# A change to a kernel

A Trainium2 kernel in raw Bass. Each change is traced through the code before it is run; then its result is given, and at the end why.

## The inputs

From the reference program:

~~~python
D_MODEL = 1024
BATCH = 1
SEQ = 256
DEPTH = 2
N_A = DEPTH // 2
N_B = DEPTH - N_A
CONV_W = 3
N_HEADS = 8
HEAD_DIM = D_MODEL // N_HEADS
BLOCK = 256
TOPK = 3
Q_CHUNK = 32
ROT_DIM = HEAD_DIM // 4
ROPE_THETA = 500000.0
MEM_LEN = 256
MEM_HEADS = 4
MEM_HEAD_DIM = D_MODEL // MEM_HEADS
D_FF = ((8 * D_MODEL + 3 * 256 - 1) // (3 * 256)) * 256
EPS = 1e-6
DEPTH_2 = 1
DN_HEADS = 8
DN_HEAD_DIM = 128
DN_WIDTH = DN_HEADS * DN_HEAD_DIM
CONV_K = 5
CHUNK = 64
MLA_HEADS = 8
Q_LORA = 512
KV_LORA = 256
NOPE_DIM = 128
ROPE_DIM = 64
V_DIM = 128
QK_DIM = NOPE_DIM + ROPE_DIM
MLA_WIDTH = MLA_HEADS * V_DIM
ROPE_THETA_2 = 10000.0
Q_BLOCK = 128
N_EXPERTS = 16
CAPACITY_FACTOR = 2
D_EXPERT = 1024
N_BRANCHES = 2
N_MOD = 6
IN_SPLITS = (3 * DN_WIDTH,
             DN_WIDTH,
             2 * DN_HEADS,
             2 * DN_HEADS,
             Q_LORA,
             KV_LORA,
             ROPE_DIM,
             N_BRANCHES * D_MODEL)
N_IN = sum(IN_SPLITS)
def setup_inputs(seed=0):
    out = dict(first_inputs(seed))
    for name, value in second_inputs(seed + 1).items():
        if name != "x":
            out[name + "_2"] = value
    return out
def setup_inputs(seed=0):
    import zlib
    import numpy as np
    out = dict(_drawn_inputs(seed))
    spreads = {}
    factors = {'norm_mem': 8.0,
     'norm_memkv': 8.0,
     'norm_ffn': 3.278,
     'norm_final': 2.714,
     'kv_norm': 8.0,
     'b_mod_2': 4.165,
     'g_mix_2': 5.612,
     'a_log_2': 2.745,
     'dn_o_gain_2': 8.0,
     'q_gain_2': 8.0,
     'w_uq_2': 3.131,
     'kv_gain_2': 8.0,
     'g_ffn_2': 5.005}
    for name, (base, spread) in spreads.items():
        noise = np.random.default_rng([zlib.crc32(name.encode()), seed]).standard_normal(out[name].shape)
        drawn = base * np.exp(spread * noise) if base else spread * noise
        out[name] = __import__('jax').numpy.asarray(drawn.astype(out[name].dtype))
    for name, factor in factors.items():
        out[name] = (out[name] * factor).astype(out[name].dtype)
    return out
~~~

## The kernel

This version passes the check below. Parts that the changes do not touch are left out, as marked.

~~~python
import math
import concourse.bass as bass
import numpy as np
from concourse import mybir
ALU = mybir.AluOpType
ACT = mybir.ActivationFunctionType
F32 = mybir.dt.float32
F32R = mybir.dt.float32r
I32 = mybir.dt.int32
AX_X = mybir.AxisListType.X
P = 128
EPS = 1e-6
# ... lines 13 to 16 left out
BANK = 512
SEQ = 256
D = 1024
KT = D // P
# ... lines 21 to 25 left out
CONV1 = 3
# ... lines 27 to 42 left out
    def do(self, fn, *after):
        self.n += 1
        def run(e):
            for sem, value in after:
                e.wait_ge(sem, value)
            fn(e).then_inc(self.sem, 1)
        self.ops.append(run)
        return (self.sem, self.n)
# ... lines 51 to 64 left out
def build(nc, A, out):
    sbuf_at = {}
    top = [0]
    def place(name, shape, dt, offset=None):
# ... lines 69 to 73 left out
        return nc.alloc_sbuf_tensor_at(name, list(shape), dt, offset=BASE + offset)
    BASE = (nc.sbuf_base + 63) // 64 * 64
    S = {n: nc.alloc_semaphore(n) for n in (
        "pe_done", "act_done", "dve_done", "pool_done", "sp_done",
        "pe_chain", "act_chain", "dve_chain", "pool_chain",
        "hi_ready", "lo_ready", "chunk_used", "act_evac", "dve_evac")}
# ... lines 80 to 86 left out
    G = bank[:4]
# ... lines 88 to 123 left out
    bank_free = [[] for _ in range(4)]
# ... lines 125 to 191 left out
    def gemm(n, source, pe_chunk, act_chunk=None, dve_chunk=None, ready=(), act_ready=(),
# ... lines 193 to 203 left out
        free = [list(bank_free[(b0 + c) % RING]) for c in range(RING)]
        for c in range(max(0, n - RING), n):
            bank_free[(b0 + c) % RING] = [(evac, e0 + c + 1)]
# ... lines 207 to 285 left out
    def tm_chunk(bh, bl, width=256, kts=KT):
        def chunk(e, c, u, slot):
            for t in range(TT):
                dst = G[u][:, t * width:(t + 1) * width]
                for k in range(kts):
                    if t == 0:
                        wait_tile(e, k)
                    xs = slice(t * P, (t + 1) * P)
                    w0, w1 = whi[slot][:, k * width:(k + 1) * width], wlo[slot][:, k * width:(k + 1) * width]
                    e.matmul(dst, bh[:, k, xs], w0, start=(k == 0), stop=False)
                    e.matmul(dst, bh[:, k, xs], w1, start=False, stop=False)
                    ins = e.matmul(dst, bl[:, k, xs], w0, start=False, stop=(k == kts - 1))
# ... lines 298 to 351 left out
    t = pool.do(lambda e: e.memset(eps[:, :], EPS))
    t_eps = pool.do(lambda e: e.memset(eps[:, 0:1], 128 * EPS), t)
# ... lines 354 to 368 left out
    act.do(lambda e: e.activation(small[:, 160:161], neg_half[:, 0:1], ACT.Square), t_nh)
# ... lines 370 to 377 left out
    def rstd_rows(src, ready, width, half=None, by_act=False):
# ... lines 379 to 381 left out
        a_ = dve.do(lambda e: e.tensor_tensor_reduce(
            out=xn[:, 0, 0:width], in0=src[:, 0, :], in1=src[:, 0, :], scale=1.0, scalar=0.0,
            op0=ALU.mult, op1=ALU.add, accum_out=ss[:, 0:1]), *ready)
        b_ = act.do(lambda e: e.activation(xn[:, 1, 0:width], src[:, 1, :], ACT.Square,
                                           accum_out=ss[:, 1:2]), *(half or ready))
        t = dve.do(lambda e: e.tensor_scalar(rs, ss, 1.0 / width, EPS, ALU.mult, ALU.add), a_, b_)
# ... lines 388 to 397 left out
    def norm_rows(src, ready, half=None, by_act=False):
        rs, t = rstd_rows(src, ready, D, half, by_act)
        t0 = dve.do(lambda e: e.tensor_scalar(xn[:, 0, :], src[:, 0, :], rs[:, 0:1], None, ALU.mult), t)
        t1 = act.do(lambda e: e.activation(xn[:, 1, :], src[:, 1, :], ACT.Copy, scale=rs[:, 1:2]), t)
# ... lines 402 to 415 left out
    def split_features(toks, gain, bias, free, also=(), into=None, behind=None, whole=None):
        tls = []
        to_hi, to_lo = into or (h_hi, h_lo)
        for j in range(KT // 2):
            tp = toks[j]
            if bias is None:
                pair = [(2 * j + kk, X[j][:, kk * SEQ:(kk + 1) * SEQ]) for kk in range(2)]
                for k, xj in pair:
                    th = act.do(lambda e, k=k, xj=xj: e.activation(to_hi[:, k, :], xj, ACT.Copy, scale=gain(k)),
# ... lines 425 to 434 left out
            for kk in range(2):
                k = 2 * j + kk
                if j % 2:
                    te = act.do(lambda e, j=j, kk=kk, k=k, xt=xt: e.activation(
                        xt[:, kk, :], X[j][:, kk * SEQ:(kk + 1) * SEQ], ACT.Identity, bias=bias(k), scale=gain(k)), tp, *also, *war)
# ... lines 440 to 455 left out
    def attention(heads, kts, scale, score, v, pbuf, ptbuf, ready, causal=None, free=(), vector=None, beside=None):
        t_soft, t_pt, t_pv = {}, {}, {}
        sc0 = 64
        def scores(h):
            b = h % 2
            w = list(ready) + ([xfree[b]] if xfree[b] else []) + ([t_soft[h - 2]] if h >= 2 else [])
            tok = None
            for t_ in range(TT):
                tok = pe.do(lambda e, h=h, t_=t_, b=b: score(e, h, t_, X[b][:, t_ * SEQ:(t_ + 1) * SEQ]), *w)
                w = []
            return tok
        def softmax(h, ts):
# ... lines 468 to 481 left out
            t = dve.do(lambda e: e.tensor_scalar(nb, mx, -scale, None, ALU.mult), t)
            for t_ in range(TT):
                te = act.do(lambda e, t_=t_: e.activation(
                    p3[:, t_, :], src[:, t_, :], ACT.Exp, bias=nb[:, t_:t_ + 1], scale=scale,
                    accum_out=den[:, t_:t_ + 1]), t, *wfree)
# ... lines 487 to 489 left out
                t2 = dve.do(lambda e, t_=t_: e.tensor_scalar(p3[:, t_, :], p3[:, t_, :], rd[:, t_:t_ + 1],
                                                             None, ALU.mult), t)
            return t2
        def turn(h, tp):
            b = h % 2
            w = [tp] + ([xfree[2]] if xfree[2] else []) + [t_id]
            for m in range(2):
                for t_ in range(TT):
                    tok = pe.do(lambda e, m=m, t_=t_, b=b: e.transpose(
                        X[2][:, m * SEQ + t_ * P:m * SEQ + (t_ + 1) * P],
                        pbuf[b][:, t_, m * P:(m + 1) * P], ident[:, :]), *w)
                    w = []
            t_pt[h] = tok
            w = [t_pv[h - 1]] if h >= 1 else []
            tc = act.do(lambda e: e.activation(ptbuf[:, :, :], X[2][:, :].rearrange("p (m q) -> p m q", m=2),
                                               ACT.Copy), tok, *w)
            xfree[2] = tc
            return tc
        def values(h, tc):
            w = [tc] + ([xfree[3]] if xfree[3] else [])
            for d in range(kts):
                for m in range(2):
                    f0 = (h * kts + d) * P
                    tok = pe.do(lambda e, d=d, m=m, f0=f0: e.matmul(
                        X[3][:, d * SEQ:(d + 1) * SEQ], v[:, m, f0:f0 + P], ptbuf[:, m, :],
                        start=(m == 0), stop=(m == 1)), *w)
                    w = []
            t_pv[h] = tok
            o3 = X[3][:, 0:kts * SEQ].rearrange("p (d q) -> p d q", d=kts)
            th = act.do(lambda e: e.activation(a_hi[:, h * kts:(h + 1) * kts, :], o3, ACT.Copy), tok, *free)
            tl = dve.do(lambda e: e.tensor_tensor(a_lo[:, h * kts:(h + 1) * kts, :], o3,
                                                  a_hi[:, h * kts:(h + 1) * kts, :].bitcast(F32),
                                                  ALU.subtract), th, *free)
            xfree[3] = tl
            return tl
        tls = []
        ts = scores(0)
        tp = softmax(0, ts)
        for h in range(heads):
            if h + 1 < heads:
                ts = scores(h + 1)
            if beside and h == 0 and "first" in beside:
                beside["first"]()
            if vector is not None and h < 4:
                modulate(vector, h)
            tc = turn(h, tp)
            if h + 1 < heads:
                tp = softmax(h + 1, ts)
            if beside and h in beside:
                beside[h]()
            tl = values(h, tc)
            tls += [tl] * kts
        tiles_of[tl] = tls
        xfree[0] = xfree[1] = t_soft[heads - 1]
        return tl
    xn_rope = place("xn_rope", [P, KT, SEQ], F32, offset=sbuf_at["xn"])
    qT = place("qT", [P, KT, SEQ], F32, offset=F0)
    kT = place("kT", [P, KT, SEQ], F32, offset=F0 + 8192)
    vv = place("vv", [P, TT, D], F32, offset=F0 + 16384)
    mem = place("mem", [P, TT, D], F32, offset=F0 + 24640)
    pb0 = place("pb0", [P, TT, SEQ], F32, offset=F0 + 32832)
    pb1 = place("pb1", [P, TT, SEQ], F32, offset=F0 + 34880)
    ptb = place("ptb", [P, 2, SEQ], F32, offset=F0 + 38976)
    ht_f = place("ht_f", [P, 2, 2, SEQ], F32, offset=F0 + 38976)
    bc_flat = place("bc_flat", [P, 2 * KT * SEQ], F32, offset=F0)
    bT = bc_flat[:, 0:KT * SEQ].rearrange("p (k t) -> p k t", k=KT)
    cT = bc_flat[:, KT * SEQ:2 * KT * SEQ].rearrange("p (k t) -> p k t", k=KT)
    PADZ = SEQ + CONV1 - 1
    zT = place("zT", [P, KT, PADZ], F32, offset=F0 + 16384)
    causal = place("causal", [P, TT, SEQ], F32, offset=F0 + 36928)
    silu_g = place("silu_g", [P, 2, SEQ], F32, offset=F0)
    prod_g = place("prod_g", [P, 2, SEQ], F32, offset=F0 + 2048)
    KEEP = F0 + 43072
    MW = D // 4
    cw = place("cw", [P, KT, 64], F32, offset=F0 + 41024)
    csil = place("csil", [P, KT], F32, offset=KEEP + 256)
    mrow = place("mrow", [P, MW], F32, offset=KEEP + 288)
    bcol = place("bcol", [P, 48], F32, offset=KEEP + 1312)
    bpair = place("bpair", [P, 16], F32, offset=KEEP + 1504)
    xgain, xbias = small[:, 140:148], small[:, 148:156]
# ... lines 570 to 575 stand in the diff
        def load(e):
            if n_:
                e.wait_ge(mod_used, 4 * (n_ - 1) + j + 1)
            e.dma_start(side[j][:, :, :], A["w_mod_2"][0].rearrange("(k p) n -> p k n", p=P)
                        [:, 2 * j:2 * j + 2, v_ * D:(v_ + 1) * D]).then_inc(side_in[j], 16)
        return load
    def modulate(v_, j):
        n_ = MOD_ORDER.index(v_)
        free = list(bank_free[3]) + [t_cw] if j == 0 else []
        def run_pe(e):
            for w in free:
                e.wait_ge(*w)
            e.wait_ge(side_in[j], 16 * (n_ + 1))
            for kk in range(2):
                for c in range(4):
                    ins = e.matmul(G[3][32 * c:32 * c + 32, 0:MW], cw[:, 2 * j + kk, 32 - v_:64 - v_],
                                   side[j][:, kk, c * MW:(c + 1) * MW], start=(j == 0 and kk == 0), stop=(j == 3 and kk == 1))
            ins.then_inc(mod_used, 1)
        pe.raw(run_pe)
        if j == 3:
            done = (mod_used, 4 * n_ + 4)
            if n_ == 0:
                t = dve.do(lambda e: e.tensor_copy(mrow[:, :], G[3][:, 0:MW]), done)
            else:
                t = dve.do(lambda e: e.tensor_tensor(mrow[:, :], mrow[:, :], G[3][:, 0:MW], ALU.add), done, t_mod["row"])
            bank_free[3] = [t]
            t_mod["row"] = t
    t_mod = {}
    mem_in = nc.alloc_semaphore("mem_in")
    def load_mem(e):
        e.dma_start(mem[:, :, :], A["mem"][0].rearrange("(t p) d -> p t d", p=P)).then_inc(mem_in, 16)
    t = pool.do(lambda e: e.memset(causal[:, :, :], 0.0))
    for t_ in range(TT):
        t = pool.do(lambda e, t_=t_: e.affine_select(
            out=causal[:, t_, :], in_=causal[:, t_, :], compare_op=ALU.is_ge, fill=-1e30,
            base=t_ * P, pattern=[[-1, SEQ]], channel_multiplier=1), t)
    t_causal = t
    rows = norm_rows(x, [(x_in, 16)])
    first_split(0)
    turned = turn_rows(xn, rows)
    t = pe.do(lambda e: e.transpose(G[3][:, 0:16], vrow[0:16, 0, :], ident[0:16, 0:16]), (mix_in, 16), t_id)
    t_gain = dve.do(lambda e: e.tensor_copy(vcol[:, 0:16], G[3][:, 0:16]), t)
    th = split_features(turned, lambda k: col("norm_mix", k), None, [t_gain])
    first_split(1)
    t = t_swap
    for j in range(2):
        tp_ = pool.do(lambda e, j=j: e.tensor_copy(pos_f[:, j, :], pos_i[:, j, :]), (pos_in, 48))
        t = pool.do(lambda e, j=j: e.tensor_scalar(ang[:, 0, :], pos_f[:, j, :], invf[:, j:j + 1], None, ALU.mult), tp_, t)
        for q, shift in ((0, 0.25), (1, 0.0)):
            t = pool.do(lambda e, s_=shift: e.tensor_scalar(ang[:, 1, :], ang[:, 0, :], 1.0 / TWO_PI, s_, ALU.mult, ALU.add), t)
            t = pool.do(lambda e: e.tensor_scalar(ang[:, 2, :], ang[:, 1, :], ROUND, None, ALU.add), t)
            t = pool.do(lambda e: e.tensor_scalar(ang[:, 1, :], ang[:, 2, :], -ROUND, None, ALU.add), t)
            for part, (a_, b_) in zip((TP1, TP2, TP3), ((0, 2), (2, 3), (3, 2))):
                t = pool.do(lambda e, p_=part, b_=b_: e.tensor_scalar(ang[:, b_, :], ang[:, 1, :], -p_, None, ALU.mult), t)
                t = pool.do(lambda e, a_=a_, b_=b_: e.tensor_tensor(ang[:, b_, :], ang[:, b_, :], ang[:, a_, :], ALU.add), t)
# ... lines 631 to 637 stand in the diff
    gemm(4, cols(W), fm_chunk(h_hi, h_lo), act_chunk=copy_bc(0), ready=[th])
    sp.raw(load_vectors)
    sp.raw(load_mem)
    V0 = X[0]
    pe.do(lambda e: e.transpose(V0[:, 0:V1], vrow[0:V1, 0, :], ident[0:V1, 0:V1]), MISC, (mix_in, 16), t_id, xfree[0])
    pe.do(lambda e: e.transpose(V0[:, 128:128 + 120], vrow[0:120, 1, :], ident[0:120, 0:120]))
    pe.do(lambda e: e.transpose(V0[:, 248:296], vrow[0:48, 2, :], ident[0:48, 0:48]))
    pairs = vpair[:, :].rearrange("r (p h) -> r h p", h=2)
    for h in range(2):
        t = pe.do(lambda e, h=h: e.transpose(V0[:, 296 + 12 * h:308 + 12 * h], pairs[:, h, :], ident[0:12, 0:12]))
    dve.do(lambda e: e.tensor_copy(vcol[:, 16:V1], V0[:, 16:V1]), t)
    dve.do(lambda e: e.tensor_copy(bcol[:, :], V0[:, 248:296]))
    by_pair = V0[:, 296:320].rearrange("p (h j c) -> p j c h", h=2, j=3)
    for j, dst in enumerate((bpair[:, 0:8], bpair[:, 8:16], xgain)):
        dve.do(lambda e, j=j, dst=dst: e.tensor_copy(dst.rearrange("p (c h) -> p c h", h=2), by_pair[:, j, :, :]))
    t_vcol = xfree[0] = dve.do(lambda e: e.tensor_copy(vcol[:, 128:248], V0[:, 128:248]))
    t = act.do(lambda e: e.activation(csil[:, :], vcol[:, vat["c_2"]:vat["c_2"] + KT], ACT.Silu), t_vcol)
    t_cw = dve.do(lambda e: e.tensor_copy(cw[:, :, 32:33], csil[:, :].rearrange("p (k a) -> p k a", a=1)), t, t_cw0)
    mem_rows = norm_rows(mem, [(mem_in, 16), th], by_act=True)
    gemm(4, cols(W, first=D), fm_chunk(h_hi, h_lo), act_chunk=copy_bc(4))
    t_bc = act_evacs()
    def conv_chunk(e, c, u, ch):
        k0 = 2 * c
        z2 = zT[:, k0:k0 + 2, CONV1 - 1:PADZ]
        ch.link(e.tensor_tensor(z2, G[u][:, :].rearrange("p (k t) -> p k t", k=2), cT[:, k0:k0 + 2, :], ALU.mult))
        for w in range(CONV1):
            for k in (k0, k0 + 1):
                y = cT[:, k, :]
                wc = vcol[:, vat["conv_w"] + w * KT + k:vat["conv_w"] + w * KT + k + 1]
                if w == 0:
                    ins = e.tensor_scalar(y, zT[:, k, 0:SEQ], wc, None, ALU.mult)
                else:
                    ins = e.scalar_tensor_tensor(out=y, in0=zT[:, k, w:w + SEQ], scalar=wc, in1=y,
                                                 op0=ALU.mult, op1=ALU.add)
                ch.link_but_one(ins, last=(w, k) == (CONV1 - 1, k0 + 1))
        y2 = cT[:, k0:k0 + 2, :]
        ch.link(e.tensor_tensor(y2, y2, bT[:, k0:k0 + 2, :], ALU.mult))
        ch.link(e.tensor_copy(a_hi[:, k0:k0 + 2, :], y2))
        return e.tensor_tensor(a_lo[:, k0:k0 + 2, :], y2, a_hi[:, k0:k0 + 2, :].bitcast(F32), ALU.subtract)
    h2 = (a_hi[:, 8:16, :], a_lo[:, 8:16, :])
    keys2 = [place("keys2a", [P, 6, SEQ], F32, offset=sbuf_at["a_lo"] + 16 * SEQ * 4),
             place("keys2b", [P, 2, SEQ], F32, offset=sbuf_at["a_hi"] + 16 * SEQ * 4)]
    t_memkv = split_features(turn_rows(xn, mem_rows), lambda k: col("norm_memkv", k), None, [t_vcol], into=h2)
    ev0 = st.evac_v
    gemm(4, cols(W, first=2 * D), fm_chunk(h_hi, h_lo), dve_chunk=conv_chunk, dve_links=9,
         dve_ready=[t_bc, t_z0, t_vcol])
    t_conv_out = dve_evacs()
    tiles_of[t_conv_out] = [(S["dve_evac"], ev0 + k // 2 + 1) for k in range(KT)]
    gemm(4, cols(A["mem_w_kv"][0]), fm_chunk(*h2), act_chunk=copy_fm(kT), ready=[t_memkv], act_ready=[t_conv_out],
         beside={j: mod_load(1, j) for j in range(4)})
    for j, (tab, n_) in enumerate(((rope1, ROT), (rope2, ROPE_2))):
        for q in range(2):
            t_rope = act.do(lambda e, j=j, q=q, tab=tab, n_=n_: e.activation(tab[:, q, :], angles[0:n_, 2 * j + q, :], ACT.Sin), t_ang)
    gemm(4, cols(A["conv_w_out"][0]), tm_chunk(a_hi, a_lo), dve_chunk=add_tm(x), ready=[t_conv_out])
    def mem_attention(l, features, into, key, vector):
        W = A["mem_w_kv"][l]
        x_ready = dve_evacs()
        rows = norm_rows(x, [x_ready])
        gemm(2, cols(W, first=D), tm_chunk(*features), act_chunk=copy_tm(vv), act_ready=[x_ready],
             beside={j: mod_load(4, j) for j in range(2)} if l else None)
        tx = split_features(turn_rows(xn, rows), lambda k: col("norm_mem", 8 * l + k), None, [all_used()], into=into)
        gemm(2, cols(W, first=D + 512), tm_chunk(*features), act_chunk=copy_tm(vv, first=512),
             beside={j: mod_load(4, 2 + j) for j in range(2)} if l else None)
        gemm(4, cols(A["mem_w_q"][l]), fm_chunk(*into), act_chunk=copy_fm(qT), ready=[tx], act_ready=[tx])
        def score(e, h, t_, dst):
            for k in (2 * h, 2 * h + 1):
                ins = e.matmul(dst, qT[:, k, t_ * P:(t_ + 1) * P], key(k), start=(k == 2 * h), stop=(k == 2 * h + 1))
            return ins
        to = attention(4, 2, 256 ** -0.5, score, vv, (pb0, pb1), ptb, [act_evacs(), dve_evacs()], free=[all_used()],
                       vector=vector)
        gemm(4, cols(A["mem_w_o"][l]), tm_chunk(a_hi, a_lo), dve_chunk=add_tm(x), ready=[to])
        for j in range(4):
            sp.raw(mod_load((2, 5)[l], j))
    def ffn(l, prepare=None, between=None, after_bank=None):
        tx = norm_to_features(x, [dve_evacs()], lambda k: col("norm_ffn", 8 * l + k), None, [all_used()], vector=(2, 5)[l])
        prepared = prepare() if prepare else None
        W = A["ffn_w_gu"][l].rearrange("(k p) (h n) -> p k h n", p=P, h=2)
        def source(c, slot):
            dst = slot[:, :].rearrange("p (k h n) -> p k h n", k=KT, h=2)
            return [(dst[:, :, h, :], W[:, :, h, bass.ds(c * P, P)]) for h in range(2)]
# ... lines 718 to 737 left out
        for b in DOWN_BANKS:
            t_, hf = b // 2, b % 2
            xs = x[:, t_, hf * BANK:(hf + 1) * BANK]
            tok = dve.do(lambda e, b=b, xs=xs: e.tensor_tensor(xs, xs, G[b][:, :], ALU.add), done[b])
            bank_free[b] = [tok]
            if after_bank:
                after_bank(t_, hf, xs, tok)
            if b == 3:
                half = [tok]
        return tok, half, extra
# ... lines 748 to 750 left out
    def down(n, source, beside, held):
        n0 = down_n["n"]
        down_n["n"] += 4
        free = [list(w) for w in bank_free]
        all_gated = dve_evacs()
        def chunk(e, c, u, slot):
# ... lines 757 to 759 left out
            for kb in ([(kk, b) for b in DOWN_BANKS for kk in range(2)] if last else
# ... lines 761 to 766 left out
                for t_ in (b // 2,):
                    for hf in (b % 2,):
                        dst = G[2 * t_ + hf][:, :]
                        w0 = whi[slot][:, kk * D + hf * BANK:kk * D + (hf + 1) * BANK]
                        w1 = wlo[slot][:, kk * D + hf * BANK:kk * D + (hf + 1) * BANK]
# ... lines 772 to 831 left out
         beside={j: mod_load(0, j) for j in range(4)})
    t1 = rope_fm(qT, KT, rope1, swap1, ROT, [act_evacs(), t_memkv], xn_rope)
    t_q = act_evacs()
    gemm(4, cols(A["mem_w_kv"][1]), fm_chunk(h_hi, h_lo), act_chunk=lambda e, c, u, ch: e.activation(
        keys2[c // 3][:, 2 * c % 6:2 * c % 6 + 2, :], G[u][:, :].rearrange("p (k t) -> p k t", k=2), ACT.Copy), ready=[t_memkv])
    def score1(e, h, t_, dst):
        return e.matmul(dst, qT[:, h, t_ * P:(t_ + 1) * P], kT[:, h, :], start=True, stop=True)
    to = attention(8, 1, 128 ** -0.5, score1, vv, (pb0, pb1), ptb, [t_q, t1, t_causal],
                   causal=causal, free=[all_used()], vector=0)
    gemm(4, cols(A["moba_w_o"][0]), tm_chunk(a_hi, a_lo), dve_chunk=add_tm(x), ready=[to])
    mem_attention(1, (h_hi, h_lo), h2, lambda k: keys2[k // 6][:, k % 6, :], 4)
    A0 = sbuf_at["a_hi"]
    XN = sbuf_at["xn"]
    mem_done = [all_used(), dve_evacs(), act_evacs()]
    gt = place("gt", [P, 2, D], F32, offset=F0)
    gtb = place("gtb", [P, 2, D], F32, offset=F0 + 24576)
    gfin = place("gfin", [P, D], F32, offset=F0 + 36928)
    mcol = place("mcol", [P, 4, KT], F32, offset=KEEP)
    dtb = place("dtb", [P, 2, 16], F32, offset=KEEP + 128)
    mexp = place("mexp", [P, D], F32, offset=F0 + 8192)
    sel = place("sel", [P, 2, P], F32, offset=F0 + 12288)
    srow = place("srow", [P, 32], F32, offset=F0 + 13312)
    gt_in, gfin_in = nc.alloc_semaphore("gt_in"), nc.alloc_semaphore("gfin_in")
    def load_late(e):
        for w in mem_done:
            e.wait_ge(*w)
        for j, v_ in enumerate((2, 5)):
            e.dma_start(gtb[:, j, :], A["b_mod_2"][:, v_ * D:(v_ + 1) * D].broadcast_to((P, D))).then_inc(gt_in, 16)
        e.dma_start(gfin[:, :], A["norm_final"].rearrange("(a d) -> a d", a=1).broadcast_to((P, D))).then_inc(gfin_in, 16)
        for j, nm in enumerate(("a_log_2", "dt_bias_2")):
            e.dma_start(dtb[:, j, :], A[nm].rearrange("a b c -> a (b c)").broadcast_to((P, 16))).then_inc(gfin_in, 16)
    act.raw(load_late)
    def modulation_prepare():
        after = [all_used(), dve_evacs()]
        row = t_mod["row"]
        t0 = dve.do(lambda e: e.memset(mexp[:, :], 0.0), *after)
        for c in range(4):
            cs = slice(32 * c, 32 * c + 32)
            t1 = dve.do(lambda e, c=c, cs=cs: e.tensor_copy(mexp[cs, c * MW:(c + 1) * MW], mrow[cs, :]), t0, row)
        t = dve.do(lambda e: e.tensor_reduce(srow[:, :], ident[:, :].rearrange("p (c v) -> p v c", c=4), AX_X, ALU.add), t_id, *after)
        for j, v_ in enumerate((2, 5)):
            t2 = dve.do(lambda e, j=j, v_=v_: e.tensor_scalar(sel[:, j, :], ones[:, :], srow[:, v_:v_ + 1], None, ALU.mult), t)
        return row, t1, t2
    def modulation_rows(prepared):
        row, t1, t2 = prepared
        for h in range(2):
            tp = pe.do(lambda e, h=h: e.transpose(X[0][:, h * P:(h + 1) * P], mrow[:, h * P:(h + 1) * P], ident[:, :]), row, xfree[0])
        for h in range(2):
            tp = pe.do(lambda e, h=h: e.transpose(X[0][:, (2 + h) * P:(3 + h) * P], mrow[:, :].rearrange("p (q h) -> p h q", h=2)[:, h, :],
                                                  ident[:, :]))
        for j, (v_, gain) in enumerate(((0, None), (1, "g_mix_2"), (3, None), (4, "g_ffn_2"))):
            src = X[0][:, 0:2 * P].rearrange("p (h c v) -> p c h v", h=2, c=4)[:, :, :, v_]
            t = dve.do(lambda e, j=j, v_=v_, src=src: e.tensor_tensor(
                mcol[:, j, :].rearrange("p (c h) -> p c h", h=2), src,
                bcol[:, 8 * v_:8 * v_ + 8].rearrange("p (c h) -> p c h", h=2), ALU.add), tp)
            if gain:
                t = dve.do(lambda e, j=j, gain=gain: e.scalar_tensor_tensor(
                    out=mcol[:, j, :], in0=mcol[:, j, :], scalar=1.0, in1=vcol[:, vat[gain]:vat[gain] + KT],
                    op0=ALU.add, op1=ALU.mult), t)
        pv = X[0][:, 2 * P:4 * P].rearrange("p (h c v) -> p v c h", h=2, c=4)
        ch2 = lambda v_: v_.rearrange("p (c h) -> p c h", h=2)
        t = dve.do(lambda e: e.tensor_tensor(ch2(xbias), pv[:, 4, :, :], ch2(bpair[:, 8:16]), ALU.add), tp, t)
        t = dve.do(lambda e: e.scalar_tensor_tensor(out=xgain, in0=xbias, scalar=1.0, in1=xgain, op0=ALU.add, op1=ALU.mult), t)
        t = dve.do(lambda e: e.tensor_tensor(ch2(xbias), pv[:, 3, :, :], ch2(bpair[:, 0:8]), ALU.add), t)
        xfree[0] = t
        tcol = t
        for j in range(2):
            for hf in range(2):
                b = 1 + hf
                hs = slice(hf * BANK, (hf + 1) * BANK)
                tp = pe.do(lambda e, j=j, b=b, hs=hs: e.matmul(X[b][:, :], sel[:, j, :], mexp[:, hs], start=True, stop=True),
                           t1, t2, xfree[b])
                xfree[b] = dve.do(lambda e, j=j, b=b, hs=hs: e.tensor_tensor(
                    gt[:, j, hs], gtb[:, j, hs], X[b][:, :], ALU.add), tp, (gt_in, 32))
        return tcol
    nrow = place("nrow", [P, TT, D], F32, offset=F0 + 16384)
    sums = small[:, 96:104]
    sum_at = lambda kind, t_, hf: sums[:, 4 * kind + 2 * t_ + hf:4 * kind + 2 * t_ + hf + 1]
    t_sums, t_y = [], {}
    def gained(t_, hf, xs, tok):
# ... lines 912 to 930 stand in the diff
    t0 = dve.do(lambda e: e.tensor_scalar(nrow[:, 0, :], xn[:, 0, :], roots[:, 2:3], None, ALU.mult), t_roots)
    t1 = act.do(lambda e: e.activation(nrow[:, 1, :], xn[:, 1, :], ACT.Copy, scale=roots[:, 3:4]), t_roots)
    turned = turn_rows(nrow, [t0, t1])
    th = split_features(turned, lambda k: mcol[:, 1, k:k + 1], lambda k: mcol[:, 0, k:k + 1], [all_used()], also=[tcol])
    dve.raw(lambda e, m=st.n + AHEAD - 1: lo_split(e, m, m % RING))
    for t_ in range(TT):
        t_x0 = dve.do(lambda e, t_=t_: e.tensor_scalar(x[:, t_, :], xn[:, t_, :], roots[:, t_:t_ + 1], None, ALU.mult), t_root1, th)
    Win = A["w_in_2"][0]
    S0 = sbuf_at["w_mod0"]
    qn = place("qn", [P, 8, SEQ], F32, offset=F0 + 8192)
    kn = place("kn", [P, 8, SEQ], F32, offset=F0 + 16384)
    vm = place("vm", [P, TT, D], F32, offset=F0 + 24576)
    AU = 14 * SEQ * 4
    lat = place("lat", [P, 6, SEQ], F32, offset=A0 + AU)
    krr = place("krr", [ROPE_2, 1, SEQ], F32, offset=A0 + AU + 6144)
    qr = place("qr", [ROPE_2, 8, SEQ], F32, offset=sbuf_at["a_lo"] + AU)
    ab = place("ab", [P, TT, 32], F32, offset=KEEP + 288)
    merged = place("merged", [P, TT, D], F32, offset=F0 + 8192)
    gat = place("gat", [P, TT, D], F32, offset=F0 + 16384)
    ga = place("ga", [P, TT, D], F32, offset=S0 + 8256)
    zs = place("zs", [P, TT, D], F32, offset=S0 + 20544)
    NS = 8
    o_all = place("o_all", [P, TT, 8, P], F32, offset=F0 + 16384)
    qfs = [place("qf0", [P, 4, SEQ], F32, offset=S0 + 8256), place("qf1", [P, 4, SEQ], F32, offset=F0 + 28672)]
    kfs = [place("kf0", [P, 4, SEQ], F32, offset=S0 + 12352), place("kf1", [P, 4, SEQ], F32, offset=F0 + 24576)]
    vfs = [place("vf0", [P, 4, SEQ], F32, offset=S0 + 16448), place("vf1", [P, 4, SEQ], F32, offset=F0 + 32832)]
    o_early = [place("o_early0", [P, 2, 4, P], F32, offset=S0 + 16448), place("o_early1", [P, 2, 4, P], F32, offset=F0 + 32832)]
    o_late = [place(f"o_late{j}", [P, 4, P], F32, offset=A0 + 2048 + 4096 * j) for j in range(2)]
    pad = place("pad", [P, 2, 2, SEQ + 4], F32, offset=S0)
    cy = place("cy", [P, 2, 2, SEQ], F32, offset=S0 + 4160)
    DR = place("DR", [P, TT, NS, CH], F32, offset=S0)
    sq2 = place("sq2", [P, 8, SEQ], F32, offset=XN)
    bsc = place("bsc", [P, TT, NS, CH], F32, offset=XN + 4096)
    bsc2 = place("bsc2", [P, TT, NS, CH], F32, offset=XN)
    vt_ = place("vt_", [P, TT, 4, P], F32, offset=XN + 4096)
    kt_ = place("kt_", [P, TT, 4, P], F32, offset=F0 + 36928)
    Sst = place("Sst", [P, NS, P], F32, offset=F0 + 36928)
    Ym = place("Ym", [P, TT, NS, CH], F32, offset=A0)
    AT = place("AT", [P, TT, NS, CH], F32, offset=A0 + 4096)
    rr = place("rr", [P, 4, P], F32, offset=A0)
    vn = place("vn", [P, 4, P], F32, offset=A0 + 4096)
    TTs = [place("TT0", [P, TT, NS, CH], F32, offset=A0 + 8192), place("TT1", [P, TT, NS, CH], F32, offset=S0 + 4160)]
    LT = place("LT", [P, TT, NS, CH], F32, offset=A0 + 12288)
    Tm = place("Tm", [P, TT, NS, CH], F32, offset=A0 + 16384)
    ks = place("ks", [P, TT, NS, P], F32, offset=A0 + 22528)
    ITs = [place("IT0", [P, TT, NS, CH], F32, offset=A0 + 30720), place("IT1", [P, TT, NS, CH], F32, offset=XN)]
    vb = place("vb", [P, 4, 4, P], F32, offset=A0 + 36864)
    blk = place("blk", [P, P], F32, offset=KEEP + 1056)
    tri = place("tri", [P, 2, P], F32, offset=sbuf_at["rope1"])
    hal = place("hal", [P, 2, P], F32, offset=F0 + 41024)
    id64 = place("id64", [P, CH], F32, offset=KEEP + 800)
    msk = place("msk", [P, 3, 2, CH], F32, offset=sbuf_at["rope1"] + 1024)
    lev = place("lev", [P, 6, CH], F32, offset=sbuf_at["rope1"] + 2560)
    gb = place("gb", [P, 8, TT, 16], F32, offset=F0 + 42048)
    glb = place("glb", [P, 2, 32], F32, offset=KEEP + 544)
    mod_done = (mod_used, 24)
    conv_silu = nc.alloc_semaphore("conv_silu")
    class Conv:
        silus = 0
        def __init__(self, grp, *free):
            self.h0, self.free = grp * 4, list(free)
            self.fin = (qfs[grp], kfs[grp], vfs[grp])
            self.padded, self.turned, self.silu = {}, {}, {}
            self.tz = None
        def source(self, c):
            v = Win.rearrange("(k p) n -> p k n", p=P)
            c0 = (c // 2) * D + self.h0 * P + (c % 2) * 256
            return lambda c_, slot: [(slot[:, :].rearrange("p (k n) -> p k n", k=KT), v[:, :, c0:c0 + 256])]
        def silu_of(self, e, c):
            e.wait_ge(*self.turned[c])
            e.activation(self.fin[c // 2][:, (c % 2) * 2:(c % 2) * 2 + 2, :], cy[:, c % 2, :, :], ACT.Silu).then_inc(conv_silu, 1)
        def chunk(self, c):
            if c == 0:
                for b in range(2):
                    for o_ in (0, SEQ + 2):
                        self.tz = dve.do(lambda e, b=b, o_=o_: e.memset(pad[:, b, :, o_:o_ + 2], 0.0), *self.free)
            self.padded[c] = (S["act_evac"], st.evac_a + 1)
            self.turned[c] = (S["dve_evac"], st.evac_v + 1)
            if c:
                Conv.silus += 1
# ... lines 1011 to 1041 left out
    t = act.do(lambda e: e.activation(sq[:, :, :], lat[:, :, :], ACT.Square), act_evacs(), th, t_x0)
# ... lines 1043 to 1046 left out
    def kr_chunk(e, c, u, slot):
# ... lines 1048 to 1052 left out
        for t_ in range(TT):
            for k in range(KT):
                w0, w1 = whi[slot][:, k * 96 + 64:k * 96 + 96], wlo[slot][:, k * 96 + 64:k * 96 + 96]
                xs = slice(t_ * P, (t_ + 1) * P)
                d_ = G[u][:, SEQ + t_ * 32:SEQ + t_ * 32 + 32]
                e.matmul(d_, h_hi[:, k, xs], w0, start=(k == 0), stop=False)
                e.matmul(d_, h_hi[:, k, xs], w1, start=False, stop=False)
                ins = e.matmul(d_, h_lo[:, k, xs], w0, start=False, stop=(k == KT - 1))
# ... lines 1061 to 1066 left out
    for j, (k0, k1) in enumerate(((0, 4), (4, 6))):
# ... lines 1068 to 1070 left out
        t2 = dve.do(lambda e, j=j, n_=(k1 - k0) * P: e.tensor_scalar(rl[:, j, :], X[j][:, 0:SEQ], 1.0 / n_, EPS, ALU.mult, ALU.add), tp, th)
# ... lines 1072 to 1107 left out
    def ukv_chunk(e, c, u, slot):
# ... lines 1109 to 1118 left out
        for t_ in range(TT):
            for hh in range(2):
                dst = X[(c + 2) % 4][:, t_ * 256 + hh * P:t_ * 256 + (hh + 1) * P]
                for k in range(2):
                    a_ = k * BANK + hh * 256 + P
                    w0, w1 = whi[slot][:, a_:a_ + P], wlo[slot][:, a_:a_ + P]
                    xs = slice(t_ * P, (t_ + 1) * P)
                    e.matmul(dst, a_hi[:, 12 + k, xs], w0, start=(k == 0), stop=False)
                    e.matmul(dst, a_hi[:, 12 + k, xs], w1, start=False, stop=False)
                    ins = e.matmul(dst, a_lo[:, 12 + k, xs], w0, start=False, stop=(k == 1))
# ... lines 1129 to 1149 left out
        pool.do(lambda e, b=b, cs=cs: e.memset(blk[cs, cs], 1.0), t)
        pool.do(lambda e, b=b, cs=cs: e.memset(hal[cs, b, :], 1.0), t)
        t2 = pool.do(lambda e, b=b, cs=cs: e.memset(tri[cs, :, cs], 1.0), t)
        pool.do(lambda e, cs=cs: e.affine_select(out=id64[cs, :], in_=id64[cs, :], compare_op=ALU.not_equal,
                                                 fill=1.0, base=0, pattern=[[-1, CH]], channel_multiplier=1), t2)
        pool.do(lambda e, cs=cs: e.affine_select(out=tri[cs, 0, cs], in_=tri[cs, 0, cs], compare_op=ALU.is_ge,
                                                 fill=0.0, base=0, pattern=[[1, CH]], channel_multiplier=-1), t2)
        pool.do(lambda e, cs=cs: e.affine_select(out=tri[cs, 1, cs], in_=tri[cs, 1, cs], compare_op=ALU.is_ge,
                                                 fill=0.0, base=0, pattern=[[-1, CH]], channel_multiplier=1), t2)
# ... lines 1159 to 1203 left out
    for t_ in range(TT):
# ... lines 1205 to 1239 left out
    class Group:
# ... lines 1241 to 1244 left out
        def setup(self, banks, bfree, *free):
# ... lines 1246 to 1249 left out
            for j in range(4):
                src = (qf, kf)[j // 2][:, (j % 2) * 2:(j % 2) * 2 + 2, :]
                squares.append(act.do(lambda e, j=j, src=src: e.activation(sq2[:, 2 * j:2 * j + 2, :], src, ACT.Square), t_s5, *free))
            yield
            for j in range(4):
                tp = pe.do(lambda e, j=j: e.matmul(B[j][:, :], ones[:, :], sq2[:, 2 * j:2 * j + 2, :].rearrange("p k t -> p (k t)"),
                                                   start=True, stop=True), squares[j], *bfree[j])
                td = act.do(lambda e, j=j: e.activation(sq2[:, 2 * j:2 * j + 2, :].rearrange("p k t -> p (k t)"), B[j][:, :],
                                                        ACT.Ln, scale=(128.0 if j < 2 else 1.0),
# ... lines 1259 to 1262 left out
            for j in range(4):
                src = (qf, kf)[j // 2][:, (j % 2) * 2:(j % 2) * 2 + 2, :]
                td = act.do(lambda e, j=j: e.activation(sq2[:, 2 * j:2 * j + 2, :], sq2[:, 2 * j:2 * j + 2, :], ACT.Exp, scale=-0.5), lengths[j])
# ... lines 1266 to 1338 left out
        def inverse(self, *free):
            TT_, T_ready = self.TT, self.T_ready
            def turn_heads(src, dst, *after):
                for t_ in range(TT):
                    b = st.bank
                    st.bank = (b + 1) % RING
                    w = [*after, *bank_free[b]]
# ... lines 1346 to 1349 left out
                    tok = act.do(lambda e, b=b, t_=t_: e.activation(
                        dst[:, t_, :, :], G[b][:, :].rearrange("p (h d) -> p h d", h=4), ACT.Copy), tp, self.t_R, *free)
                    bank_free[b] = [tok]
                return tok
            def small_mm(out_bank, lhs, rhs, t_, *w):
                for s_ in range(NS):
                    for b in range(2):
                        cs = slice(64 * b, 64 * b + 64)
                        tok = pe.do(lambda e, cs=cs, s_=s_: e.matmul(out_bank[cs, s_ * 64:s_ * 64 + 64], lhs[cs, t_, s_, :],
                                                                     rhs[cs, t_, s_, :], start=True, stop=True), *w)
                        w = ()
                return tok
# ... lines 1362 to 1383 left out
            def scaled_keys(after):
                for t_ in range(TT):
                    for d_ in range(2):
                        gv = streams(ek, self.h0)[:, t_, d_, :].rearrange("p (h a) -> p h a", a=1).broadcast_to((P, 4, P))
                        tok = pool.do(lambda e, t_=t_, d_=d_, gv=gv: e.tensor_tensor(
                            ks[:, t_, d_ * 4:d_ * 4 + 4, :], kt_[:, t_, :, :], gv, ALU.mult), after, t_gates, *free, pool_last())
                return tok
            def scaled_values(after):
                for step in range(4):
                    for d_ in range(2):
                        t_, b, cs, tok_ = place_of(d_, step)
                        gv = streams(beta, self.h0)[cs, t_, d_, :].rearrange("p (h a) -> p h a", a=1).broadcast_to((64, 4, P))
                        tok = pool.do(lambda e, t_=t_, cs=cs, step=step, gv=gv: e.tensor_tensor(
                            vb[cs, step, :, :], vt_[cs, t_, :, :], gv, ALU.mult), after, t_gates, *free, pool_last())
                return tok
# ... lines 1399 to 1543 left out
    weave(group[0].recur(), group[1].setup(G, bank_free, group[0].t_ksvb, group[0].t_T))
# ... lines 1545 to 1563 left out
    class OutNorm:
# ... lines 1565 to 1568 left out
        def squares(self, *ready):
            sq_ = osq[self.grp]
            self.t = act.do(lambda e: e.activation(sq_[:, :, :, :], self.o, ACT.Square), *ready)
        def gated(self, *ready):
            zv = zs[:, :, :].rearrange("p t (h d) -> p t h d", h=8)[:, :, self.h0:self.h0 + 4, :]
            for c in range(2):
                hs = slice(2 * c, 2 * c + 2)
                self.tz = dve.do(lambda e, hs=hs: e.tensor_tensor(self.o[:, :, hs, :], self.o[:, :, hs, :], zv[:, :, hs, :], ALU.mult),
                                 self.t, *ready)
        def lengths(self, by_act):
            sq_ = osq[self.grp]
            t = dve.do(lambda e: e.tensor_reduce(self.r0.rearrange("p (t h) -> p t h", t=TT), sq_[:, :, :, :], AX_X, ALU.add), self.t)
            t = dve.do(lambda e: e.tensor_scalar(self.r0, self.r0, 1.0 / P, EPS, ALU.mult, ALU.add), t)
# ... lines 1582 to 1587 left out
        def scaled(self):
            rv = self.r1.rearrange("p (t h a) -> p t h a", t=TT, a=1)
            self.ts = {}
            for c in range(2):
                hs = slice(2 * c, 2 * c + 2)
                for t_ in range(TT):
                    self.ts[c] = dve.do(lambda e, hs=hs, t_=t_: e.tensor_tensor(
                        self.o[:, t_, hs, :], self.o[:, t_, hs, :], rv[:, t_, hs, :].broadcast_to((P, 2, P)), ALU.mult), self.tr, self.tz)
        def features(self, j, bk, *free):
# ... lines 1597 to 1606 left out
            th = act.do(lambda e: e.activation(hi, x3, ACT.Copy, scale=gain), tp)
# ... lines 1608 to 1612 left out
    def first_norm():
# ... lines 1614 to 1622 left out
        for j in range(2):
            b = st.bank
            st.bank = (b + 1) % RING
            bank_free[b] = [onorm[0].features(j, G[b], *bank_free[b])]
# ... lines 1627 to 1637 left out
    def dn_part(e, dst, slot, ks):
        for t in range(TT):
            xs = slice(t * P, (t + 1) * P)
            for k in ks:
# ... lines 1642 to 1645 left out
                e.matmul(d_, f_hi(k)[:, xs], w0, start=(k == 0 and t == 0), stop=False)
                e.matmul(d_, f_hi(k)[:, xs], w1, start=False, stop=False)
                ins = e.matmul(d_, f_lo(k)[:, xs], w0, start=False, stop=(k == KT - 1 and t == TT - 1))
# ... lines 1649 to 1658 left out
    dn_free = [list(bank_free[(st.bank + c) % RING]) for c in range(2)]
# ... lines 1660 to 1769 left out
    def row_squares(c, t_in):
        for t_ in range(TT):
            cs = slice(c * 256, (c + 1) * 256)
            if c < 3:
                t_sq.append(act.do(lambda e, t_=t_: e.activation(jx[:, t_, cs], x[:, t_, cs], ACT.Square,
                                                                 accum_out=ssq[:, t_, c:c + 1]), t_in, t_merged))
            else:
                t_sq.append(dve.do(lambda e, t_=t_: e.tensor_tensor_reduce(
                    out=jx[:, t_, cs], in0=x[:, t_, cs], in1=x[:, t_, cs], scale=1.0, scalar=0.0,
                    op0=ALU.mult, op1=ALU.add, accum_out=ssq[:, t_, c:c + 1]), t_in, t_merged))
# ... lines 1780 to 1784 left out
    def router_part(c):
        for t_ in range(TT):
            for k in (2 * c, 2 * c + 1):
                tok = pe.do(lambda e, t_=t_, k=k: e.matmul(
                    X[2 + t_][:, 0:E], xr[:, k, t_ * P:(t_ + 1) * P], rwg[:, k, :],
                    start=(k == 0), stop=(k == KT - 1)), t_xr[c], t_rw, xfree[2 + t_])
        return tok
# ... lines 1792 to 1806 left out
    t = dve.do(lambda e: e.tensor_scalar(rq, rq, 1.0 / D, EPS, ALU.mult, ALU.add), t)
# ... lines 1808 to 1818 left out
    def rows_hi(t_):
        act.do(lambda e: e.activation(x_hi[:, t_, :], x[:, t_, :], ACT.Copy, scale=rs[:, t_:t_ + 1]), t_rs, all_used())
    def rows_lo(t_):
        tn = act.do(lambda e: e.activation(xn[:, t_, :], x[:, t_, :], ACT.Copy, scale=rs[:, t_:t_ + 1]), t_rs)
# ... lines 1823 to 1828 left out
    for t_ in range(TT):
# ... lines 1830 to 1841 left out
    for t_ in range(TT):
# ... lines 1843 to 1853 left out
    for t_ in range(TT):
# ... lines 1855 to 1859 left out
    for t_ in range(TT):
# ... lines 1861 to 1863 left out
    for t_ in range(TT):
# ... lines 1865 to 1867 left out
    for k in range(KT):
        b = k % 4
        for n_, (t_, part) in enumerate((t_, part) for t_ in range(TT) for part in (x_hi, x_lo)):
            tp = pe.do(lambda e, b=b, k=k, t_=t_, part=part, n_=n_: e.matmul(
                G[b][:, :], part[:, t_, (k // 2) * 256:(k // 2 + 1) * 256].rearrange("p (q h) -> p h q", h=2)[:, k % 2, :], Sa[:, t_, :],
                start=(n_ == 0), stop=(n_ == 3)), t_S[t_], t_rows[t_], *bank_free[b])
        xe_at[k] = act.do(lambda e, b=b, k=k: e.activation(xeT[:, k, :], G[b][:, :], ACT.Identity,
                                                           bias=xbias[:, k:k + 1], scale=xgain[:, k:k + 1]), tp, *cap_free)
        bank_free[b] = [xe_at[k]]
# ... lines 1877 to 1899 left out
    def pe_experts(e):
# ... lines 1901 to 1941 left out
        def residual_in():
            for t_ in range(TT):
                for hf in range(2):
                    e.matmul(G[2 * t_ + hf][:, :], ident[:, :], x[:, t_, hf * BANK:(hf + 1) * BANK], start=True, stop=False)
        def group_out(g_):
            e.wait_ge(e_yev, 4 * g_ + 4)
            for t_ in range(TT):
                for hf in range(2):
                    e.matmul(G[2 * t_ + hf][:, :], GT[:, g_, t_ * P:(t_ + 1) * P], ye[:, g_, hf * BANK:(hf + 1) * BANK],
# ... lines 1951 to 2017 left out
    for t_ in range(TT):
        for hf in range(2):
            cs = slice(hf * BANK, (hf + 1) * BANK)
            t = act.do(lambda e, t_=t_, hf=hf, cs=cs: e.activation(
                xn[:, t_, cs], G[2 * t_ + hf][:, :], ACT.Square, scale=D ** -0.5, accum_out=msq[:, 2 * t_ + hf:2 * t_ + hf + 1]),
                (e_out, outs - 4 + 2 * t_ + hf + 1))
        t = dve.do(lambda e, t_=t_: e.scalar_tensor_tensor(
            out=rstd[:, t_:t_ + 1], in0=msq[:, 2 * t_:2 * t_ + 1], scalar=EPS, in1=msq[:, 2 * t_ + 1:2 * t_ + 2],
# ... lines 2026 to 2028 left out
    for t_ in range(TT):
        for hf in range(2):
            cs = slice(hf * BANK, (hf + 1) * BANK)
            t = dve.do(lambda e, t_=t_, hf=hf, cs=cs: e.scalar_tensor_tensor(
                out=x[:, t_, cs], in0=G[2 * t_ + hf][:, :], scalar=rstd[:, t_:t_ + 1], in1=gf2[:, cs],
# ... lines 2034 to 2056 left out
~~~

## The check

Each version is built for the chip and then run in the instruction-level simulator with its race detector on. The run must end, and the outputs must be finite and agree with the reference within bounds. A version can fail by a data race, a semaphore race, a deadlock, NaN or inf, wrong values, a read of memory that it has not written, or a refusal by the build. The simulator fills memory that was never written with NaN and refuses most reads of bytes that still belong to an earlier tile. The race detector takes semaphore waits and drains, with what follows from them, as order. Queue order serves between TensorE's matmuls and transposes, except in the row-tile case below; on another engine it does not order a compute instruction's write after an earlier compute instruction's read, whatever the distance. It also counts as data races, when nothing orders them, two engines on one PSUM bank and 32-partition quadrant, reads included; two matmuls from different row tiles of one tiling mode into one bank and quadrant; and two Pool instructions in which different Q7 cores both read or both write the same 16 partitions, the cores being counted from each operand's start partition. A wait on an engine's compute instruction covers its earlier compute instructions. Most reads of SBUF or PSUM bytes last written under another tensor's name are refused, padding included.

## Change 1, to the kernel above

~~~diff
--- before.py
+++ after.py
@@ -570,6 +570,7 @@
     mod_used = nc.alloc_semaphore("mod_used")
     side_in = [nc.alloc_semaphore(f"mod_in{s}") for s in range(RING)]
     t_cw0 = pool.do(lambda e: e.memset(cw[:, :, :], 0.0))
+    t_z0 = pool.do(lambda e: e.memset(zT[:, :, 0:CONV1 - 1], 0.0))
     MOD_ORDER = (1, 2, 3, 0, 4, 5)
     def mod_load(v_, j):
         n_ = MOD_ORDER.index(v_)
@@ -631,7 +632,6 @@
             t = pool.do(lambda e, s_=shift: e.tensor_scalar(ang[:, 3, :], ang[:, 2, :], s_ * TWO_PI, 3.1415925, ALU.add, ALU.min), t)
             t = pool.do(lambda e, j=j, q=q: e.tensor_scalar(angles[:, 2 * j + q, :], ang[:, 3, :], -3.1415925, None, ALU.max), t)
     t_ang = t
-    t_z0 = pool.do(lambda e: e.memset(zT[:, :, 0:CONV1 - 1], 0.0))
     W = A["conv_w_in"][0]
     def copy_bc(first):
         return lambda e, c, u, ch: e.activation(bc_flat[:, (first + c) * BANK:(first + c + 1) * BANK], G[u][:, :], ACT.Copy)
@@ -912,19 +912,19 @@
         hs = slice(hf * BANK, (hf + 1) * BANK)
         b = 2 * t_ + hf
         if b != DOWN_BANKS[-1]:
-            bank_free[b] = [act.do(lambda e: e.activation(G[b][:, :], xs, ACT.Square, scale=D ** -0.5, accum_out=sum_at(0, t_, hf)), tok)]
+            bank_free[b] = [act.do(lambda e: e.activation(G[b][:, :], xs, ACT.Square, accum_out=sum_at(0, t_, hf)), tok)]
         t_y[t_, hf] = dve.do(lambda e: e.tensor_tensor(xn[:, t_, hs], xs, gfin[:, hs], ALU.mult), tok, (gfin_in, 48))
         t_sums.append(act.do(lambda e: e.activation(nrow[:, t_, hs], xn[:, t_, hs], ACT.Square, scale=D ** -0.5, accum_out=sum_at(1, t_, hf)),
                              t_y[t_, hf]))
         if b == DOWN_BANKS[-1]:
             bank_free[b] = [dve.do(lambda e: e.tensor_tensor_reduce(
-                out=G[b][:, :], in0=xs, in1=xs, scale=1.0 / D, scalar=0.0, op0=ALU.mult, op1=ALU.add, accum_out=sum_at(0, t_, hf)), tok)]
+                out=G[b][:, :], in0=xs, in1=xs, scale=1.0, scalar=0.0, op0=ALU.mult, op1=ALU.add, accum_out=sum_at(0, t_, hf)), tok)]
         t_sums.append(bank_free[b][0])
     tx, tx1, tcol = ffn(1, modulation_prepare, modulation_rows, gained)
     C_Z, C_B, C_CQ, C_CKV, C_KR, C_G = 3072, 4096, 4128, 4640, 4896, 4960
     vq, roots = small[:, 104:108], small[:, 108:112]
     t = dve.do(lambda e: e.tensor_reduce(vq, sums.rearrange("p (q f) -> p q f", f=2), AX_X, ALU.add), *t_sums)
-    t = dve.do(lambda e: e.tensor_scalar(vq[:, 0:2], vq[:, 0:2], EPS, None, ALU.add), t)
+    t = dve.do(lambda e: e.tensor_scalar(vq[:, 0:2], vq[:, 0:2], 1.0 / D, EPS, ALU.mult, ALU.add), t)
     t = dve.do(lambda e: e.scalar_tensor_tensor(out=vq[:, 2:4], in0=vq[:, 0:2], scalar=EPS, in1=vq[:, 2:4], op0=ALU.mult, op1=ALU.add), t)
     t_roots = pool.do(lambda e: e.tensor_tensor(roots[:, 2:4], vq[:, 2:4], neg_half[:, 0:2], ALU.pow), t, t_nh)
     t_root1 = pool.do(lambda e: e.tensor_tensor(roots[:, 0:2], vq[:, 0:2], neg_half[:, 0:2], ALU.pow), t_roots)
~~~

### Trace

1. The diff in order. Hunk 1 adds on the Pool queue, after `t_cw0`, the memset of `zT[:, :, 0:CONV1 - 1]`, named `t_z0`. Hunk 2 removes the same memset from after `t_ang = t`. Hunk 3 drops `scale=D ** -0.5` from the ACT Square that writes `G[b]` and `sum_at(0, t_, hf)`; changes `scale=1.0 / D` to `1.0` in the DVE `tensor_tensor_reduce` for the last bank; and turns the add of EPS on `vq[:, 0:2]` into multiply by `1.0 / D`, then add EPS. No semaphore, bank or shape is new.

2. The moved bytes. PADZ = 256 + 3 - 1 = 258, so a `zT` row is 1032 bytes, and 8 rows take 8256 bytes: F0+16384 to F0+24640. The memset covers 8 bytes at each of F0+16384, F0+17416, ..., F0+23608. `mem` starts at F0+24640, exactly past the end. `cw` at F0+41024 and `causal` at F0+36928 are apart. `zT` is placed before line 570, so the name exists at the new point.

3. Neighbours on Pool. Before it stands `t_cw0`'s memset of `cw`, after it that of `causal`; all three write disjoint bytes. Each starts at partition 0 and covers 128, so each Q7 core keeps to its own 16 partitions in all of them. The chained `t` starting from `t_swap` is not disturbed, because the result goes to its own name.

4. Who writes the pads between the new point and the first read? `conv_chunk` writes columns 2 to 257 of `zT`: chunk 0 rows 0 and 1, chunk 3 rows 6 and 7. It reads `zT[:, k, w:w + SEQ]`: at w=0 columns 0 to 255, pads included. `vv` shares the region, but `copy_tm(vv)` runs in `mem_attention`, after the convolution. `load_mem` fills only F0+24640 onward. `bc_flat` ends at F0+16384. No printed writer intervenes.

5. Could the angle temporaries lie under the pads? The places of `ang`, `pos_f`, `pos_i`, `angles` and `invf` are left out. The old memset had no wait, and directly followed an instruction that reads `ang[:, 3, :]` and writes `angles[:, 3, :]`; those two slices therefore could not touch the pads without a race. Earlier slices were completed by the chain of waits, so the old order does not clear them. That remains open, with nothing printed placing them there.

6. Waits that went with the old position. `dve_ready=[t_bc, t_z0, t_vcol]` used to hold the convolution until the angle chain ended, since a wait on a later Pool token covers earlier ones. Now `t_z0` is satisfied early. Which access could have leaned on that? The convolution writes `zT`, `cT`, `a_hi` and `a_lo` blocks 0 to 7. The consumer of `angles` still waits explicitly: the ACT `Sin` has `t_ang`. Its `act_ready=[t_conv_out]` predecessor in ACT's queue puts the Sin after the convolution, so `angles` could not share the convolution's outputs in the passing code. Only `ang`, `pos_f`, `pos_i` and `invf` could, and their places are left out. Later buffers such as `pb0` are guarded by `act_evacs()` from gemms behind that Sin, which itself waited on `t_ang`.

7. The wait for the pads themselves: `t_z0` is (pool_done, n) with a smaller n, captured in the tuple by `do`. Attached to the memset itself, it still orders the DVE read after the write.

8. The sums. Before: for each half, ACT gives the sum of (x·D^-0.5)² = sum x²/1024; the last bank gives scale 1/D times x². Now all four kind-0 cells hold sum x². `sum_at(0, t_, hf)` is column 2·t_+hf, columns 0 to 3; the reduce pairs them into `vq[:, 0:2]`. The new `tensor_scalar` gives sum/1024 + EPS, as before.

9. Is kind 1 scaled twice? Its Square on `nrow` keeps `D ** -0.5`, columns 4 to 7 reduce to `vq[:, 2:4]`, and the new multiplication covers only columns 0 and 1. The next line uses the normalised `vq[:, 0:2]` times EPS, unchanged. All three branches agree.

10. The elementwise outputs in `G[b]` grow by 1024, but in the printed lines are only scratch, in fp32. The Trainium skill's ScalarE page gives the activation as `func(scale * in + bias)`; without a scale the plain square is meant. Two-operation `tensor_scalar` with immediates is the form that `rstd_rows` already has on similar `[P, 2]` operands; legal on VectorE in SBUF.

11. Weighing: the arithmetic is equivalent. The riskiest new access is the early pad memset together with the shorter `t_z0` wait; the pads are closed by `dve_ready` holding `t_z0`, and the angles by `t_ang` on the Sin. What remains is a race or overwrite through an unseen placement of `ang`, `pos_f`, `pos_i` or `invf`, which no printed line supports. A pass is forecast.

Verdict before the run: it passes the check (chance of passing: 77 in 100).

### Result

The version passed the check. It also gave the right result on a Trainium2 chip.

## Why change 1 passed

A near version failed with a data race:

~~~text
RaceCondition: Single-core race (core 0)
WRITE(nrow_117) without proper synchronization with prior op WRITE(nrow_117) which is DVE instruction #608, but this WRITE is only synchronized with DVE instructions through #607.
Prior Instruction I-15769 : DVE TENSOR_TENSOR_REDUCE wait:S[dve_done]>=263 out=[dt.float32@nrow_117_set+512:[[2048, 128], [1, 512]], dt.float32@small_68_set+97:[[192, 128], [1, 1]]] in=[dt.float32@x_75_set+512:[[2048, 128], [1, 512]], dt.float32@x_75_set+512:[[2048, 128], [1, 512]], 0, 0.0009765625] isa_opcode=174 verify=True op_name=TENSOR_TENSOR_REDUCE rd1_en=True subdim=0 shape=CustomDveShape.TTSS imm2=0.0 row=1 perf_max=0 stateful=False 
[cut]
~~~

From that version to this one:

~~~diff
--- before.py
+++ after.py
@@ -913,5 +913,5 @@
         b = 2 * t_ + hf
         if b != DOWN_BANKS[-1]:
-            bank_free[b] = [act.do(lambda e: e.activation(G[b][:, :], xs, ACT.Square, scale=D ** -0.5, accum_out=sum_at(0, t_, hf)), tok)]
+            bank_free[b] = [act.do(lambda e: e.activation(G[b][:, :], xs, ACT.Square, accum_out=sum_at(0, t_, hf)), tok)]
         t_y[t_, hf] = dve.do(lambda e: e.tensor_tensor(xn[:, t_, hs], xs, gfin[:, hs], ALU.mult), tok, (gfin_in, 48))
         t_sums.append(act.do(lambda e: e.activation(nrow[:, t_, hs], xn[:, t_, hs], ACT.Square, scale=D ** -0.5, accum_out=sum_at(1, t_, hf)),
@@ -919,5 +919,5 @@
         if b == DOWN_BANKS[-1]:
             bank_free[b] = [dve.do(lambda e: e.tensor_tensor_reduce(
-                out=nrow[:, t_, hs], in0=xs, in1=xs, scale=1.0 / D, scalar=0.0, op0=ALU.mult, op1=ALU.add, accum_out=sum_at(0, t_, hf)), tok)]
+                out=G[b][:, :], in0=xs, in1=xs, scale=1.0, scalar=0.0, op0=ALU.mult, op1=ALU.add, accum_out=sum_at(0, t_, hf)), tok)]
         t_sums.append(bank_free[b][0])
     tx, tx1, tcol = ffn(1, modulation_prepare, modulation_rows, gained)
@@ -925,5 +925,5 @@
     vq, roots = small[:, 104:108], small[:, 108:112]
     t = dve.do(lambda e: e.tensor_reduce(vq, sums.rearrange("p (q f) -> p q f", f=2), AX_X, ALU.add), *t_sums)
-    t = dve.do(lambda e: e.tensor_scalar(vq[:, 0:2], vq[:, 0:2], EPS, None, ALU.add), t)
+    t = dve.do(lambda e: e.tensor_scalar(vq[:, 0:2], vq[:, 0:2], 1.0 / D, EPS, ALU.mult, ALU.add), t)
     t = dve.do(lambda e: e.scalar_tensor_tensor(out=vq[:, 2:4], in0=vq[:, 0:2], scalar=EPS, in1=vq[:, 2:4], op0=ALU.mult, op1=ALU.add), t)
     t_roots = pool.do(lambda e: e.tensor_tensor(roots[:, 2:4], vq[:, 2:4], neg_half[:, 0:2], ALU.pow), t, t_nh)
~~~

The reading that breaks most easily here is the scratch output of the sum in `gained`. For `b == DOWN_BANKS[-1]` the DVE `tensor_tensor_reduce` needs only its `accum_out`, and waits only for `tok`. Just before it, ACT is given `nrow[:, t_, hs]` as scratch for the other sum, waiting for `t_y[t_, hf]`. Neither waits for the other, so they may not share bytes. `out=G[b][:, :]` keeps them apart. On that bank ACT's first Square is skipped, the add that read `G[b]` is `tok`, and `bank_free[b]` carries the reduce's token on.

The near version had `out=nrow[:, t_, hs]`. The message names DVE #608, the reduce at `nrow_117_set+512`, as the prior write, and a later write of `nrow` ordered only through #607. Likely that is the ACT Square, with #607 as `t_y`; the message as shown does not name it. The rule comes from the message and the check: off TensorE, two instructions that write the same bytes need a wait or an explicit drain between them.

The rest holds in the code: the four raw sums meet one `1.0 / D` before EPS, and the moved memset is still awaited through `dve_ready=[t_bc, t_z0, t_vcol]`.

The trace in hindsight. The forecast was right. Steps 8 and 9 decided the arithmetic, steps 4 and 7 the moved memset. The recount agrees: 1032 bytes a row, 8256 in all, ending at F0+24640, the last pad at F0+23608. Steps 5 and 6 rested on left-out places of `ang`, `pos_f` and `angles`; the simulator pass settles that the earlier memset and the shorter wait meet no race in this build. The trace weighed the `G[b]` scratch only in step 10, for size and dtype, and did not ask whether the reduce and ACT's Square on `nrow` could collide, which is where the near version failed.

To carry over. When a reduction's throwaway elementwise output is retargeted, check which other engine uses the same bytes as scratch and whether either instruction waits for the other, since both may wait only for earlier tokens.
